# A change to a kernel

A Trainium2 kernel in Tile. Each change is traced through the code before it is run; then its result is given, and at the end why.

## The inputs

From the reference program:

~~~python
D_MODEL = 1024
BATCH = 1
SEQ = 512
DEPTH = 2
HEAD_DIM = 64
ATTN_GROUPS = ((128, 1), (512, 4), (2048, 16))
N_GROUPS = len(ATTN_GROUPS)
HEADS_PER_GROUP = 6
N_ATTN_HEADS = N_GROUPS * HEADS_PER_GROUP
ATTN_WIDTH = N_ATTN_HEADS * HEAD_DIM
ATTN_OUT_WIDTH = HEADS_PER_GROUP * HEAD_DIM
NUM_BUCKETS = 32
MAX_DISTANCE = 2048
RET_HEADS = 4
RET_QK_DIM = 256
RET_V_DIM = 2 * RET_QK_DIM
RET_QK_WIDTH = RET_HEADS * RET_QK_DIM
RET_V_WIDTH = RET_HEADS * RET_V_DIM
RET_CHUNK = 128
ROPE_BASE = 10000.0
D_FF = -(-8 * D_MODEL // (3 * 256)) * 256
ALPHA = (2 * DEPTH) ** 0.25
BETA = (8 * DEPTH) ** -0.25
LN_EPS = 1e-5
GN_EPS = 1e-5
SPLIT_SIZES = (ATTN_WIDTH, ATTN_WIDTH, ATTN_WIDTH,
               RET_QK_WIDTH, RET_QK_WIDTH, RET_V_WIDTH, RET_V_WIDTH,
               D_MODEL, D_MODEL)
IN_COLS = sum(SPLIT_SIZES)
SPLIT_POINTS = tuple(int(v) for v in np.cumsum(SPLIT_SIZES)[:-1])
kernel_name = "hybrid_dilated_attn_retention_deepnorm"
def setup_inputs(seed: int = 0) -> dict:
    key = jax.random.key(seed)
    ks = jax.random.split(key, 14)
    f32 = jnp.float32
    def nrm(k, shape, scale):
        return jax.random.normal(k, shape, f32) * scale
    return {
        "x": nrm(ks[0], (BATCH, SEQ, D_MODEL), 1.0),
        "rel_bias": nrm(ks[1], (NUM_BUCKETS, N_ATTN_HEADS), 0.2),
        "w_in": nrm(ks[2], (DEPTH, D_MODEL, IN_COLS), D_MODEL ** -0.5),
        "b_in": nrm(ks[3], (DEPTH, IN_COLS), 0.02),
        "w_attn_proj": nrm(ks[4], (DEPTH, ATTN_OUT_WIDTH, D_MODEL), BETA * ATTN_OUT_WIDTH ** -0.5),
        "w_ret_proj": nrm(ks[5], (DEPTH, RET_V_WIDTH, D_MODEL), BETA * RET_V_WIDTH ** -0.5),
        "w_out": nrm(ks[6], (DEPTH, D_MODEL, D_MODEL), BETA * D_MODEL ** -0.5),
        "ln1_g": 1.0 + nrm(ks[7], (DEPTH, D_MODEL), 0.02),
        "ln1_b": nrm(ks[8], (DEPTH, D_MODEL), 0.02),
        "w_ffn_gate": nrm(ks[9], (DEPTH, D_MODEL, D_FF), D_MODEL ** -0.5),
        "w_ffn_up": nrm(ks[10], (DEPTH, D_MODEL, D_FF), D_MODEL ** -0.5),
        "w_ffn_down": nrm(ks[11], (DEPTH, D_FF, D_MODEL), BETA * D_FF ** -0.5),
        "ln2_g": 1.0 + nrm(ks[12], (DEPTH, D_MODEL), 0.02),
        "ln2_b": nrm(ks[13], (DEPTH, D_MODEL), 0.02),
    }
def setup_inputs(seed=0):
    import zlib
    import numpy as np
    out = dict(_drawn_inputs(seed))
    spreads = {}
    factors = {'rel_bias': 8.0, 'b_in': 8.0}
    for name, (base, spread) in spreads.items():
        noise = np.random.default_rng([zlib.crc32(name.encode()), seed]).standard_normal(out[name].shape)
        drawn = base * np.exp(spread * noise) if base else spread * noise
        out[name] = __import__('jax').numpy.asarray(drawn.astype(out[name].dtype))
    for name, factor in factors.items():
        out[name] = (out[name] * factor).astype(out[name].dtype)
    return out
~~~

## The kernel

This version passes the check below.

~~~python
import math
from collections import deque
from contextlib import ExitStack
import numpy as np
import concourse.bass as bass
import concourse.tile as tile
from concourse import mybir
from concourse._compat import with_exitstack
F32 = mybir.dt.float32
F32R = mybir.dt.float32r
AF = mybir.ActivationFunctionType
ALU = mybir.AluOpType
PSUM = bass.MemoryType.PSUM
DRAM = bass.MemoryType.DRAM
P = 128
S = 512
D = 1024
KD = D // P
NI = S // P
DEPTH = 2
HD = 64
HPG = 6
NG = 3
GW = HPG * HD
AW = NG * GW
NB = 32
MAXD = 2048
RH = 4
RQ = 256
RV = 512
FF = 2816
COLS = 11648
C_QA, C_KA, C_VA = 0, AW, 2 * AW
C_QR = 3 * AW
C_KR = C_QR + RH * RQ
C_VR = C_KR + RH * RQ
C_GR = C_VR + RH * RV
C_GA = C_GR + RH * RV
C_GB = C_GA + D
ALPHA = (2 * DEPTH) ** 0.25
EPS = 1e-5
NEG = -1e30
L0, L1 = 383, 255
FPARTS = ((0, 6), (6, 14), (14, 22))
@with_exitstack
def hybrid_kernel(ctx, tc, x, rel_bias, w_in, b_in, w_attn_proj, w_ret_proj, w_out,
                  ln1_g, ln1_b, w_ffn_gate, w_ffn_up, w_ffn_down, ln2_g, ln2_b,
                  c_cos, c_sin, c_dec, c_hot, c_id, out):
    nc = tc.nc
    pe, act, dve, pool = nc.tensor, nc.scalar, nc.vector, nc.gpsimd
    keep = ctx.enter_context(tc.tile_pool(name="keep", bufs=1))
    rawp = ctx.enter_context(tc.tile_pool(name="rawp", bufs=3))
    wp = ctx.enter_context(tc.tile_pool(name="wp", bufs=5))
    opp = ctx.enter_context(tc.tile_pool(name="opp", bufs=12))
    wk = ctx.enter_context(tc.tile_pool(name="wk", bufs=4))
    sm = ctx.enter_context(tc.tile_pool(name="sm", bufs=4))
    bcp = ctx.enter_context(tc.tile_pool(name="bcp", bufs=2))
    drp = ctx.enter_context(tc.tile_pool(name="drp", bufs=1, space=DRAM))
    psm = ctx.enter_context(tc.tile_pool(name="psm", bufs=5, space=PSUM))
    psx = ctx.enter_context(tc.tile_pool(name="psx", bufs=3, space=PSUM))
    ident = keep.tile([P, P], F32, name="ident")
    cos = keep.tile([P, S], F32, name="cos")
    sin = keep.tile([P, S], F32, name="sin")
    mhalf = keep.tile([P, 1], F32, name="mhalf")
    xh = keep.tile([P, KD, S], F32R, name="xh")
    xl = keep.tile([P, KD, S], F32R, name="xl")
    yaT = keep.tile([P, NG, S], F32, name="yaT")
    dve.memset(mhalf, -0.5)
    def mm(ps, a, b, start, stop):
        pe.matmul(ps, lhsT=a, rhs=b, start=start, stop=stop)
    def mm3(ps, ah, al, bh, bl, start, stop):
        mm(ps, ah, bh, start, False)
        mm(ps, ah, bl, False, False)
        mm(ps, al, bh, False, stop)
    def psum_m():
        return psm.tile([P, S], F32, tag="mm", name="ps")
    def psum_x():
        return psx.tile([P, S], F32, tag="aux", name="px")
    def hilo(src, hi, lo):
        act.copy(out=hi, in_=src)
        dve.tensor_tensor(out=lo, in0=src, in1=hi.bitcast(F32), op=ALU.subtract)
    def raw_load(src, a, b):
        r = rawp.tile([P, 2048], F32, tag="raw", name="raw")
        v = r[:, : a * b].rearrange("p (a b) -> p a b", a=a)
        nc.sync.dma_start(v, src)
        return v
    def unit(v):
        a, b = v.shape[1], v.shape[2]
        h = wp.tile([P, 1024], F32R, tag="whi", name="whi")
        l = wp.tile([P, 1024], F32R, tag="wlo", name="wlo")
        h = h[:, : a * b].rearrange("p (a b) -> p a b", a=a)
        l = l[:, : a * b].rearrange("p (a b) -> p a b", a=a)
        hilo(v, h, l)
        return h, l
    def rows(w):
        return w.rearrange("(k p) c -> p k c", p=P)
    def slot(name="op"):
        return opp.tile([P, 2, S], F32R, tag="op", name=name)
    def bcast(src, n):
        b = bcp.tile([P, S], F32, tag="bc", name="bc")
        pool.dma_start(b[:, :n], src.partition_broadcast(P))
        return b[:, :n]
    def rstd_of(var):
        ve = sm.tile([P, 1], F32, tag="ve", name="ve")
        y = sm.tile([P, 1], F32, tag="ry", name="ry")
        t = sm.tile([P, 1], F32, tag="rt", name="rt")
        dve.tensor_scalar(ve, var, EPS, None, op0=ALU.add)
        pool.tensor_tensor(out=y, in0=ve, in1=mhalf, op=ALU.pow)
        dve.scalar_tensor_tensor(out=t, in0=y, scalar=ve, in1=y, op0=ALU.mult, op1=ALU.mult)
        dve.tensor_scalar(t, t, -0.5, 1.5, op0=ALU.mult, op1=ALU.add)
        dve.tensor_tensor(out=y, in0=y, in1=t, op=ALU.mult)
        return y
    def to_xT(src, i):
        def one(hf):
            px = psum_x()
            for d in range(4):
                pe.transpose(px[:, d * P:(d + 1) * P], src[:, (4 * hf + d) * P:(4 * hf + d + 1) * P], ident)
            pv = px.rearrange("p (d t) -> p d t", d=4)
            hilo(pv, xh[:, 4 * hf:4 * hf + 4, i * P:(i + 1) * P], xl[:, 4 * hf:4 * hf + 4, i * P:(i + 1) * P])
        return [lambda hf=hf: one(hf) for hf in range(2)]
    side, rate, credit = deque(), [1.0], [0.0]
    def tick():
        if side:
            credit[0] += rate[0]
            while side and credit[0] >= 1.0:
                credit[0] -= 1.0
                side.popleft()()
    def pace(ticks):
        rate[0], credit[0] = len(side) / ticks, 0.0
    def drain():
        while side:
            side.popleft()()
    def nothing():
        pass
    def wstat(u, cols, halves=False):
        ps = psum_m()
        h, l = u
        for k in range(KD):
            mm3(ps, h[:, k, cols], l[:, k, cols], xh[:, k], xl[:, k], k == 0, k == KD - 1)
            tick()
        return ps
    def wstat_halves(us):
        pss = [psum_m() for _ in us]
        for t in range(2):
            ts_ = slice(t * 256, (t + 1) * 256)
            for (h, l), ps in zip(us, pss):
                for k in range(KD):
                    mm3(ps[:, ts_], h[:, k], l[:, k], xh[:, k, ts_], xl[:, k, ts_], k == 0, k == KD - 1)
                    tick()
        return pss
    def xstat(units, n, st, evict, token_outer=False):
        ks = [(u, kk) for u in units for kk in range(u[0].shape[1])]
        nk = len(ks)
        def one(ps, j, i):
            (h, l), kk = ks[j]
            sh, sl = st(j, i)
            mm(ps, sh, h[:, kk], j == 0, False)
            mm(ps, sh, l[:, kk], False, False)
            mm(ps, sl, h[:, kk], False, j == nk - 1)
            tick()
        if token_outer:
            for i in range(NI):
                ps = psum_m()[:, :n]
                for j in range(nk):
                    one(ps, j, i)
                evict(i, ps)
        else:
            pss = [psum_m()[:, :n] for _ in range(NI)]
            for j in range(nk):
                for i in range(NI):
                    one(pss[i], j, i)
                    if j == nk - 1:
                        evict(i, pss[i])
    def x_tok(k, i):
        return xh[:, k, i * P:(i + 1) * P], xl[:, k, i * P:(i + 1) * P]
    def x_res(k, r):
        return xh[:, k, r::4], xl[:, k, r::4]
    nc.sync.dma_start(ident, c_id)
    with tc.tile_pool(name="init", bufs=1) as ip:
        xt = ip.tile([P, NI, D], F32, name="xt")
        for i in range(NI):
            nc.sync.dma_start(xt[:, i], x[i * P:(i + 1) * P])
        pool.dma_start(cos, c_cos)
        pool.dma_start(sin, c_sin)
        for i in range(NI):
            for f in to_xT(xt[:, i], i):
                f()
        hot = ip.tile([NB + 1, L0 + 2 * L1], F32, name="hot")
        tab = ip.tile([NB + 1, NG * HPG], F32, name="tab")
        bv = ip.tile([HPG, L0 + 2 * L1], F32, name="bv")
        pool.dma_start(hot, c_hot)
        dve.memset(tab[NB:NB + 1], NEG)
        pool.dma_start(tab[:NB], rel_bias)
        bias_d = drp.tile([HPG, L0 + 2 * L1], F32, name="bias_d")
        for g, (o, n) in enumerate(((0, L0), (L0, L1), (L0 + L1, L1))):
            px = psum_x()
            mm(px[:HPG, :n], tab[:, g * HPG:(g + 1) * HPG], hot[:, o:o + n], True, True)
            dve.tensor_copy(bv[:, o:o + n], px[:HPG, :n])
        pool.dma_start(bias_d, bv)
        bias_r = drp.tile([P, HPG * (L0 + 2 * L1)], F32, name="bias_r")
        pool.dma_start(bias_r, bias_d.rearrange("h n -> (h n)").partition_broadcast(P))
    spill = drp.tile([S, D], F32, name="spill")
    bflat = bias_r[:]
    def toeplitz(h, off, n):
        return bass.AP(tensor=bflat.tensor, offset=bflat.offset + h * (L0 + 2 * L1) + off + P - 1,
                       ap=[[HPG * (L0 + 2 * L1) - 1, P], [1, n]])
    def quarter_units(w, c0, n):
        units = []
        for kq in range(2):
            r = raw_load(w[:, 4 * kq:4 * kq + 4, c0:c0 + n], 4, n)
            units += [unit(r[:, 0:2]), unit(r[:, 2:4])]
        return units
    def attention_pair(hp, qk, v, yp, aw, bias):
        h0 = 2 * hp
        y = yp.tile([P, 2, NI, P], F32, tag="y", name="y", bufs=2)
        nm = sm.tile([P, 2, NI, 2], F32, tag="nm", name="nm", bufs=2)
        ls = sm.tile([P, 2, NI, 2], F32, tag="ls", name="ls", bufs=2)
        work = {}
        def scores(i, od, hh):
            pr, tk = slice(hh * HD, (hh + 1) * HD), slice(i * P, (i + 1) * P)
            px = psum_x()
            j0 = 1 if od == 0 and i == 0 else 0
            n0 = j0 * P
            if od == 0:
                mm(px[:, n0:2 * P], qk[0][pr, 0, tk], qk[0][pr, 1, (i - 1 + j0) * P:(i + 1) * P], True, True)
            else:
                for j in range(2):
                    mm(px[:, j * P:(j + 1) * P], qk[1 + j][pr, 0, tk], qk[1 + j][pr, 1, tk], True, True)
            s = aw.tile([P, 2 * P], F32, tag="s", name="s")
            m_, l_ = nm[:, od, i, hh:hh + 1], ls[:, od, i, hh:hh + 1]
            dve.tensor_tensor_reduce(out=s[:, n0:], in0=px[:, n0:2 * P], in1=bias[hh][:, od, n0:],
                                     scale=-1.0, scalar=3e38, op0=ALU.add, op1=ALU.min, accum_out=m_)
            act.activation(out=s[:, n0:], in_=s[:, n0:], func=AF.Exp, bias=m_, scale=-1.0, accum_out=l_)
            work[i, od, hh] = (px, s, j0)
        def turn(i, od, hh):
            px, s, j0 = work[i, od, hh]
            for j in range(j0, 2):
                pe.transpose(px[:, (2 + j) * P:(3 + j) * P], s[:, j * P:(j + 1) * P], ident)
            sT = aw.tile([P, 2 * P], F32, tag="sT", name="sT")
            act.copy(out=sT[:, j0 * P:], in_=px[:, (2 + j0) * P:])
            work[i, od, hh] = (px, sT, j0)
        def values(i, od, hh):
            px, sT, j0 = work.pop((i, od, hh))
            cs = slice((h0 + hh) * HD, (h0 + hh + 1) * HD)
            vs = (v[0][:, i - 1, cs] if i else None, v[0][:, i, cs]) if od == 0 else (v[1][:, i, cs], v[2][:, i, cs])
            for j in range(j0, 2):
                mm(px[:, :HD], sT[:, j * P:(j + 1) * P], vs[j], j == j0, j == 1)
            dve.tensor_copy(y[:, od, i, hh * HD:(hh + 1) * HD], px[:, :HD])
        fa = sm.tile([P, 2, NI, 2], F32, tag="fa", name="fa", bufs=2)
        def weigh():
            exd = drp.tile([S, 4], F32, tag="exd", name="exd", bufs=2)
            exd2 = drp.tile([S, 2], F32, tag="exd2", name="exd2", bufs=2)
            pk = sm.tile([P, NI, 4], F32, tag="pk", name="pk", bufs=2)
            pool.tensor_copy(pk[:, :, 0:2], nm[:, 1])
            pool.tensor_copy(pk[:, :, 2:4], ls[:, 1])
            pool.dma_start(exd.rearrange("(l r) c -> l r c", r=4), pk)
            qb = sm.tile([P, NI, 4], F32, tag="qb", name="qb", bufs=2)
            pool.dma_start(qb, exd.rearrange("(i p) c -> p i c", p=P))
            mn = sm.tile([P, NI, 2], F32, tag="mn", name="mn", bufs=2)
            ea = sm.tile([P, 2, NI, 2], F32, tag="ea", name="ea", bufs=2)
            wa = sm.tile([P, NI, 2], F32, tag="wa", name="wa", bufs=2)
            wb = sm.tile([P, NI, 2], F32, tag="wb", name="wb", bufs=2)
            ma, mb = nm[:, 0], qb[:, :, 0:2]
            dve.tensor_tensor(out=mn, in0=ma, in1=mb, op=ALU.min)
            dve.tensor_tensor(out=ea[:, 0], in0=mn, in1=ma, op=ALU.subtract)
            dve.tensor_tensor(out=ea[:, 1], in0=mn, in1=mb, op=ALU.subtract)
            act.activation(out=ea, in_=ea, func=AF.Exp)
            dve.tensor_tensor(out=wa, in0=ea[:, 0], in1=ls[:, 0], op=ALU.mult)
            dve.tensor_tensor(out=wb, in0=ea[:, 1], in1=qb[:, :, 2:4], op=ALU.mult)
            dve.tensor_tensor(out=wa, in0=wa, in1=wb, op=ALU.add)
            dve.reciprocal(out=wa, in_=wa)
            dve.tensor_tensor(out=wb, in0=ea[:, 1], in1=wa, op=ALU.mult)
            pool.dma_start(exd2.rearrange("(i p) c -> p i c", p=P), wb)
            pool.dma_start(fa[:, 1], exd2.rearrange("(l r) c -> l r c", r=4))
            dve.tensor_tensor(out=fa[:, 0], in0=ea[:, 0], in1=wa, op=ALU.mult)
        def scale(od):
            yv = y[:, od].rearrange("p i (h e) -> p i h e", h=2)
            pool.tensor_tensor(out=yv, in0=yv, in1=fa[:, od].unsqueeze(3).to_broadcast([P, NI, 2, HD]), op=ALU.mult)
        def place(od):
            px = psum_x()
            for i in range(NI):
                pe.transpose(px[:, i * P:(i + 1) * P], y[:, od, i], ident)
            if od == 0:
                act.copy(out=yaT[:, hp], in_=px)
            else:
                yr = yaT[:, hp].rearrange("p (l r) -> p r l", r=4)
                dve.tensor_tensor(out=yr, in0=yr, in1=px.rearrange("p (r l) -> p r l", r=4), op=ALU.add)
        blocks = [(i, od, hh) for i in range(NI) for od in range(2) for hh in range(2)]
        ops = []
        for t in range(len(blocks) + 2):
            for lag, f in ((2, values), (1, turn), (0, scores)):
                if 0 <= t - lag < len(blocks):
                    ops.append(lambda f=f, b=blocks[t - lag]: f(*b))
        ops.append(weigh)
        tail = [lambda: (scale(0), scale(1)), nothing, nothing, lambda: place(0), nothing, lambda: place(1)]
        return ops, tail
    for ly in range(DEPTH):
        w_l = rows(w_in[ly])
        b_l = b_in[ly]
        bT = sm.tile([P, COLS // P], F32, tag="bT", name="bT", bufs=2)
        braw = sm.tile([COLS // P, P], F32, tag="braw", name="braw", bufs=1)
        pool.dma_start(braw, b_l.rearrange("(a b) -> a b", b=P))
        def bias_cols(bT=bT, braw=braw):
            px = psum_x()
            pe.transpose(px[:, :COLS // P], braw, ident[:COLS // P, :COLS // P])
            dve.tensor_copy(bT, px[:, :COLS // P])
        side.append(bias_cols)
        def bcol(c):
            return bT[:, c // P:c // P + 1]
        heads = [{} for _ in range(RH)]
        def rotary(h):
            rot = []
            for c0 in (C_QR + h * RQ, C_KR + h * RQ):
                r = raw_load(w_l[:, :, c0:c0 + RQ], KD, RQ)
                prod = []
                for t in range(2):
                    ps = wstat(unit(r[:, :, t * P:(t + 1) * P]), slice(0, P))
                    pr = []
                    for tb in (cos, sin):
                        m = wk.tile([P, S], F32, tag="w2", name="rp")
                        dve.scalar_tensor_tensor(out=m, in0=ps, scalar=bcol(c0 + t * P), in1=tb, op0=ALU.add, op1=ALU.mult)
                        pr.append(m)
                    prod.append(pr)
                (t1c, t1s), (t2c, t2s) = prod
                pool.tensor_tensor(out=t1c, in0=t1c, in1=t2s, op=ALU.subtract)
                pool.tensor_tensor(out=t1s, in0=t1s, in1=t2c, op=ALU.add)
                pair = []
                for src in (t1c, t1s):
                    o_ = slot("rot")
                    hilo(src, o_[:, 0], o_[:, 1])
                    pair.append(o_)
                rot.append(pair)
            heads[h]["q"], heads[h]["k"] = rot
        def ret_values(h):
            c0 = C_VR + h * RV
            bb = bcast(b_l[c0:c0 + RV], RV)
            vr = [slot("vr") for _ in range(NI)]
            def ev(i, ps):
                t = wk.tile([P, S], F32, tag="w2", name="vt")
                dve.tensor_tensor(out=t, in0=ps, in1=bb, op=ALU.add)
                hilo(t, vr[i][:, 0], vr[i][:, 1])
            xstat(quarter_units(w_l, c0, RV), RV, x_tok, ev)
            heads[h]["v"] = vr
        with tc.tile_pool(name="attn", bufs=1) as ap_, tc.tile_pool(name="attw", bufs=3) as aw:
            v = []
            for g in range(NG):
                c0 = C_VA + g * GW
                vg = ap_.tile([P, NI, GW], F32, name=f"v{g}")
                bb = bcast(b_l[c0:c0 + GW], GW)
                def ev(i, ps, vg=vg, bb=bb):
                    dve.tensor_tensor(out=vg[:, i], in0=ps, in1=bb, op=ALU.add)
                xstat(quarter_units(w_l, c0, GW), GW, x_tok if g == 0 else x_res, ev, token_outer=(g == 0))
                if g == 0:
                    drain()
                v.append(vg)
            tail = []
            for hp in range(HPG // 2):
                bias = []
                for hh in range(2):
                    h = 2 * hp + hh
                    b = aw.tile([P, 2, 2 * P], F32, tag="bias", name="bias")
                    pool.dma_start(b[:, 0], toeplitz(h, 0, 2 * P))
                    pool.dma_start(b[:, 1, :P], toeplitz(h, L0, P))
                    pool.dma_start(b[:, 1, P:], toeplitz(h, L0 + L1, P))
                    bias.append(b)
                qk = []
                pace(2 * NG * KD)
                for g in range(NG):
                    c = g * GW + hp * P
                    r = rawp.tile([P, 2048], F32, tag="raw", name="raw")
                    r = r.rearrange("p (k q c) -> p k q c", k=KD, q=2)
                    nc.sync.dma_start(r[:, :, 0], w_l[:, :, C_QA + c:C_QA + c + P])
                    nc.sync.dma_start(r[:, :, 1], w_l[:, :, C_KA + c:C_KA + c + P])
                    t = opp.tile([P, 2, S], F32, tag="op", name="qk")
                    for j in range(2):
                        cc = (C_QA, C_KA)[j] + c
                        ps = wstat(unit(r[:, :, j]), slice(0, P))
                        o_, i_ = t[:, j], ps
                        if g:
                            o_ = o_.rearrange("p (r l) -> p r l", r=4)
                            i_ = i_.rearrange("p (l r) -> p r l", r=4)
                        dve.tensor_scalar(o_, i_, bcol(cc), (HD ** -0.5, 1.0)[j], op0=ALU.add, op1=ALU.mult)
                    qk.append(t)
                drain()
                ops, t_ = attention_pair(hp, qk, v, ap_, aw, bias)
                side.extend(ops[:16] + tail + ops[16:])
                tail = t_
            side.extend([nothing] * 14 + tail)
            pace(4 * KD + KD * NI)
            rotary(0)
            ret_values(0)
            drain()
        with tc.tile_pool(name="ret", bufs=1) as rp:
            acc = rp.tile([P, KD, S], F32, name="acc")
            wr_l = rows(w_ret_proj[ly])
            def ret_scores(h):
                dec = rp.tile([P, S], F32, tag="dec", name="dec", bufs=2)
                pool.dma_start(dec, c_dec[h])
                pa, pb, pc = slot("pa"), slot("pb"), slot("pc")
                spots = ((pa, 0), (pb, 0), (pc, 0), (pb, 384))
                heads[h]["p"] = spots
                def one(j):
                    n = S - j * P
                    ps = psum_x()[:, :n]
                    for d in range(2):
                        k_, q_ = heads[h]["k"][d], heads[h]["q"][d]
                        mm3(ps, k_[:, 0, j * P:(j + 1) * P], k_[:, 1, j * P:(j + 1) * P],
                            q_[:, 0, j * P:], q_[:, 1, j * P:], d == 0, d == 1)
                    t = wk.tile([P, S], F32, tag="w2", name="pt")
                    dve.tensor_tensor(out=t[:, :n], in0=ps, in1=dec[:, :n], op=ALU.mult)
                    sl, o = spots[j]
                    hilo(t[:, :n], sl[:, 0, o:o + n], sl[:, 1, o:o + n])
                return [lambda j=j: one(j) for j in range(NI)]
            def ret_outputs(h):
                ys = [rp.tile([P, RV], F32, tag="yb", name="yb", bufs=4) for _ in range(NI)]
                heads[h]["y"] = ys
                def one(i):
                    po = psum_x()
                    for j in range(i + 1):
                        sl, o = heads[h]["p"][j]
                        o += (i - j) * P
                        vr = heads[h]["v"][j]
                        mm3(po, sl[:, 0, o:o + P], sl[:, 1, o:o + P], vr[:, 0], vr[:, 1], j == 0, j == i)
                    st = sm.tile([P, 6], F32, tag="st", name="st")
                    mv = sm.tile([P, 2], F32, tag="mv", name="mv")
                    dve.bn_stats(out=st, in_=po)
                    dve.bn_aggr(out=mv, in_=st)
                    rs = rstd_of(mv[:, 1:2])
                    dve.tensor_scalar(ys[i], po, mv[:, 0:1], rs, op0=ALU.subtract, op1=ALU.mult)
                return [lambda i=i: one(i) for i in range(NI)]
            def ret_gates(h):
                c0 = C_GR + h * RV
                bb = bcast(b_l[c0:c0 + RV], RV)
                gs = [rp.tile([P, RV], F32, tag="gs", name="gs", bufs=4) for _ in range(NI)]
                def ev(i, ps):
                    dve.tensor_tensor(out=gs[i], in0=ps, in1=bb, op=ALU.add)
                    act.activation(out=gs[i], in_=gs[i], func=AF.Silu)
                xstat(quarter_units(w_l, c0, RV), RV, x_tok, ev)
                heads[h]["g"] = gs
            def ret_turn(h):
                ys, gs = heads[h]["y"], heads[h]["g"]
                for i in range(NI):
                    pool.tensor_tensor(out=ys[i], in0=ys[i], in1=gs[i], op=ALU.mult)
                yt = heads[h]["yt"] = []
                def one(t):
                    px = psum_x()
                    for i in range(NI):
                        pe.transpose(px[:, i * P:(i + 1) * P], ys[i][:, t * P:(t + 1) * P], ident)
                    o_ = slot("yt")
                    hilo(px, o_[:, 0], o_[:, 1])
                    yt.append(o_)
                return [lambda t=t: one(t) for t in range(NI)]
            def ret_proj_unit(h, d2):
                r = raw_load(wr_l[:, 4 * h:4 * h + 4, d2 * 512:(d2 + 1) * 512], 4, 512)
                return [unit(r[:, :, q * 256:(q + 1) * 256]) for q in range(2)]
            def ret_proj(h, u, e):
                ps = psum_m()
                cs = slice(e * P, (e + 1) * P)
                yt = heads[h]["yt"]
                for t in range(NI):
                    mm3(ps, u[0][:, t, cs], u[1][:, t, cs], yt[t][:, 0], yt[t][:, 1], t == 0, t == NI - 1)
                    tick()
                return ps
            def ret_proj_all(h):
                for d2 in range(2):
                    for q, u in enumerate(ret_proj_unit(h, d2)):
                        for e in range(2):
                            d = 4 * d2 + 2 * q + e
                            ps = ret_proj(h, u, e)
                            if h == 0:
                                act.copy(out=acc[:, d], in_=ps)
                            else:
                                dve.tensor_tensor(out=acc[:, d], in0=acc[:, d], in1=ps, op=ALU.add)
            for h in range(RH):
                if h:
                    side.extend([nothing] * 8 + ret_turn(h - 1))
                    pace(4 * KD)
                    rotary(h)
                    drain()
                    side.extend([nothing] * 2)
                    ops = ret_scores(h)
                    ret_proj_all(h - 1)
                    side.extend(ops)
                    pace(KD * NI)
                    ret_values(h)
                    drain()
                    side.extend(ret_outputs(h))
                else:
                    side.extend(ret_scores(h) + [nothing] * 2 + ret_outputs(h))
                pace(KD * NI)
                ret_gates(h)
                drain()
            side.extend([nothing] * 8 + ret_turn(RH - 1))
            ya = []
            for t in range(NG):
                o_ = slot("ya")
                hilo(yaT[:, t], o_[:, 0], o_[:, 1])
                ya.append(o_)
            wa_l = rows(w_attn_proj[ly])
            mg = []
            pace(4 * KD)
            for dp in range(KD // 2):
                ra = raw_load(w_l[:, :, C_GA + dp * 256:C_GA + (dp + 1) * 256], KD, 256)
                rb = raw_load(w_l[:, :, C_GB + dp * 256:C_GB + (dp + 1) * 256], KD, 256)
                sg = []
                for r, c in ((ra, C_GA), (rb, C_GB)):
                    for e in range(2):
                        ps = wstat(unit(r[:, :, e * P:(e + 1) * P]), slice(0, P))
                        t = wk.tile([P, S], F32, tag="w2", name="sg")
                        act.activation(out=t, in_=ps, func=AF.Sigmoid, bias=bcol(c + (2 * dp + e) * P))
                        sg.append(t)
                drain()
                ua = unit(raw_load(wa_l[:, :, dp * 256:(dp + 1) * 256], NG, 256))
                ur = unit(raw_load(wr_l[:, 4 * RH - 4:, dp * 256:(dp + 1) * 256], 4, 256))
                for e in range(2):
                    d = 2 * dp + e
                    cs = slice(e * P, (e + 1) * P)
                    ps = psum_m()
                    for t in range(NG):
                        mm3(ps, ua[0][:, t, cs], ua[1][:, t, cs], ya[t][:, 0], ya[t][:, 1], t == 0, t == NG - 1)
                    sa, sb = sg[e], sg[2 + e]
                    dve.tensor_tensor(out=sa, in0=sa, in1=ps, op=ALU.mult)
                    ps = ret_proj(RH - 1, ur, e)
                    dve.tensor_tensor(out=acc[:, d], in0=acc[:, d], in1=ps, op=ALU.add)
                    pool.tensor_tensor(out=sb, in0=sb, in1=acc[:, d], op=ALU.mult)
                    dve.tensor_tensor(out=sa, in0=sa, in1=sb, op=ALU.add)
                    o_ = slot("mg")
                    hilo(sa, o_[:, 0], o_[:, 1])
                    mg.append(o_)
        with tc.tile_pool(name="fin", bufs=1) as fp:
            xt = fp.tile([P, NI, D], F32, name="xtok")
            res = x if ly == 0 else spill
            pool.dma_start(xt, res.rearrange("(i p) d -> p i d", p=P))
            stats = [fp.tile([P, 2, 6], F32, tag=f"stats{i}", name="stats") for i in range(NI)]
            def ln_par(gsrc, bsrc):
                g_ = fp.tile([P, D], F32, tag="lng", name="lng")
                b_ = fp.tile([P, D], F32, tag="lnb", name="lnb")
                pool.dma_start(g_, gsrc.partition_broadcast(P))
                pool.dma_start(b_, bsrc.partition_broadcast(P))
                return g_, b_
            def norm(i, g_, b_):
                xi = xt[:, i]
                mv = sm.tile([P, 2], F32, tag="mv", name="mv")
                dve.bn_aggr(out=mv, in_=stats[i])
                rs = rstd_of(mv[:, 1:2])
                dve.scalar_tensor_tensor(out=xi, in0=xi, scalar=mv[:, 0:1], in1=g_, op0=ALU.subtract, op1=ALU.mult)
                dve.scalar_tensor_tensor(out=xi, in0=xi, scalar=rs, in1=b_, op0=ALU.mult, op1=ALU.add)
            def residual(i, hf, ps, first, last):
                o_ = xt[:, i, hf * 512:(hf + 1) * 512]
                if first:
                    dve.scalar_tensor_tensor(out=o_, in0=o_, scalar=ALPHA, in1=ps, op0=ALU.mult, op1=ALU.add)
                else:
                    dve.tensor_tensor(out=o_, in0=o_, in1=ps, op=ALU.add)
                if last:
                    dve.bn_stats(out=stats[i][:, hf], in_=o_)
            g_, b_ = ln_par(ln1_g[ly], ln1_b[ly])
            wo_l = rows(w_out[ly])
            def m_tok(k, i):
                return mg[k][:, 0, i * P:(i + 1) * P], mg[k][:, 1, i * P:(i + 1) * P]
            rate[0], credit[0] = 0.5, 0.0
            for hf in range(2):
                def evo(i, ps, hf=hf):
                    residual(i, hf, ps, True, True)
                    if hf == 1:
                        norm(i, g_, b_)
                        if i == 0:
                            side.extend([nothing] * 5)
                        side.extend([nothing] * 2 + to_xT(xt[:, i], i))
                xstat(quarter_units(wo_l, hf * 512, 512), 512, m_tok, evo, token_outer=(hf == 1))
            g2, b2 = ln_par(ln2_g[ly], ln2_b[ly])
            wg_l, wu_l, wd_l = rows(w_ffn_gate[ly]), rows(w_ffn_up[ly]), rows(w_ffn_down[ly])
            for part, (f0, f1) in enumerate(FPARTS):
                ht = []
                for fpair in range(f0 // 2, f1 // 2):
                    rg = raw_load(wg_l[:, :, fpair * 256:(fpair + 1) * 256], KD, 256)
                    ru = raw_load(wu_l[:, :, fpair * 256:(fpair + 1) * 256], KD, 256)
                    early = None
                    if fpair == 0:
                        early = wstat_halves([unit(r[:, :, e * P:(e + 1) * P]) for e in range(2) for r in (rg, ru)])
                    for e in range(2):
                        cs = slice(e * P, (e + 1) * P)
                        pg = early[2 * e] if early else wstat(unit(rg[:, :, cs]), slice(0, P))
                        t = wk.tile([P, S], F32, tag="w2", name="sl")
                        act.activation(out=t, in_=pg, func=AF.Silu)
                        pu = early[2 * e + 1] if early else wstat(unit(ru[:, :, cs]), slice(0, P))
                        dve.tensor_tensor(out=t, in0=t, in1=pu, op=ALU.mult)
                        o_ = slot("ht")
                        hilo(t, o_[:, 0], o_[:, 1])
                        ht.append(o_)
                    drain()
                def h_tok(k, i, ht=ht):
                    return ht[k][:, 0, i * P:(i + 1) * P], ht[k][:, 1, i * P:(i + 1) * P]
                last = part == len(FPARTS) - 1
                rate[0], credit[0] = 0.5, 0.0
                for hf in range(2):
                    units = []
                    for a in range(f0, f1, 4):
                        n = min(4, f1 - a)
                        r = raw_load(wd_l[:, a:a + n, hf * 512:(hf + 1) * 512], n, 512)
                        units += [unit(r[:, q:q + 2]) for q in range(0, n, 2)]
                    def evd(i, ps, hf=hf, part=part, last=last):
                        residual(i, hf, ps, part == 0, last)
                        if last and hf == 1:
                            norm(i, g2, b2)
                            if ly == DEPTH - 1:
                                nc.sync.dma_start(out[i * P:(i + 1) * P], xt[:, i])
                            else:
                                pool.dma_start(spill[i * P:(i + 1) * P], xt[:, i])
                                if i == 0:
                                    side.extend([nothing] * 5)
                                side.extend([nothing] * 2 + to_xT(xt[:, i], i))
                    xstat(units, 512, h_tok, evd, token_outer=(last and hf == 1))
def _bucket(dist):
    me = NB // 2
    large = me + (np.log(np.maximum(dist, me) / me) / np.log(MAXD / me) * (NB - me)).astype(np.int32)
    return np.where(dist < me, dist, np.minimum(large, NB - 1)).astype(np.int32)
def _constants():
    half = RQ // 2
    pos = np.arange(S, dtype=np.float32)
    inv = np.float32(10000.0) ** (-np.arange(half, dtype=np.float32) / np.float32(half))
    ang = (inv[:, None] * pos[None]).astype(np.float32)
    n = np.arange(S)[None, :] - np.arange(P)[:, None]
    dec = np.zeros((RH, P, S), np.float32)
    for h in range(RH):
        lg = math.log(1.0 - 2.0 ** (-5.0 - h))
        dec[h] = np.where(n >= 0, np.exp(lg * np.maximum(n, 0)), 0.0) * RQ ** -0.5
    hot = np.zeros((NB + 1, L0 + 2 * L1), np.float32)
    i0 = np.arange(L0)
    rel0 = 255 - i0
    b0 = np.where((rel0 >= 0) & (rel0 <= 128), _bucket(np.clip(rel0, 0, 128)), NB)
    i1 = np.arange(L1)
    rel1 = 127 - i1
    bk = _bucket(np.maximum(rel1, 0) * 4)
    b1 = np.where(rel1 >= 0, bk, NB)
    b2 = np.where((rel1 >= 0) & (rel1 % 4 == 0), bk, NB)
    hot[b0, i0] = 1.0
    hot[b1, L0 + i1] = 1.0
    hot[b2, L0 + L1 + i1] = 1.0
    return {"cos": np.cos(ang).astype(np.float32), "sin": np.sin(ang).astype(np.float32), "dec": dec,
            "hot": hot, "id": np.eye(P, dtype=np.float32)}
_INS = ["x", "rel_bias", "w_in", "b_in", "w_attn_proj", "w_ret_proj", "w_out", "ln1_g", "ln1_b",
        "w_ffn_gate", "w_ffn_up", "w_ffn_down", "ln2_g", "ln2_b"]
def kernel(**inputs):
    import concourse.bacc as bacc
    from concourse.bass_utils import run_bass_kernel_spmd
    nc = bacc.Bacc("TRN2", target_bir_lowering=False, num_devices=1)
    arrays, args = {}, []
    for name in _INS:
        a = np.ascontiguousarray(inputs[name])
        if name == "x":
            a = a.reshape(S, D)
        arrays[f"in_{name}"] = a
    for name, a in _constants().items():
        arrays[f"const_{name}"] = np.ascontiguousarray(a)
    for name, a in arrays.items():
        args.append(nc.dram_tensor(name, a.shape, mybir.dt.from_np(a.dtype), kind="ExternalInput").ap())
    args.append(nc.dram_tensor("out", (S, D), F32, kind="ExternalOutput").ap())
    with tile.TileContext(nc) as tc:
        hybrid_kernel(tc, *args)
    r = run_bass_kernel_spmd(nc, [arrays], core_ids=[0])
    return r.results[0]["out"].reshape(1, S, D)
~~~

## The check

Each version is built for the chip and then run in the instruction-level simulator with its race detector on. The run must end, and the outputs must be finite and agree with the reference within bounds. A version can fail by a data race, a semaphore race, a deadlock, NaN or inf, wrong values, a read of memory that it has not written, or a refusal by the build. The simulator fills memory that was never written with NaN and refuses most reads of bytes that still belong to an earlier tile. Tile gives a tile its slot at its first write; tiles of one tag take their slots in the order in which the code first writes them, while other ready work may be reordered; a deadlock over slots is found when the kernel is built.

## Change 1, to the kernel above

~~~diff
--- before.py
+++ after.py
@@ -41,6 +41,7 @@
 EPS = 1e-5
 NEG = -1e30
 L0, L1 = 383, 255
+LAG = (1, 2)
 FPARTS = ((0, 6), (6, 14), (14, 22))
 @with_exitstack
 def hybrid_kernel(ctx, tc, x, rel_bias, w_in, b_in, w_attn_proj, w_ret_proj, w_out,
@@ -52,12 +53,12 @@
     rawp = ctx.enter_context(tc.tile_pool(name="rawp", bufs=3))
     wp = ctx.enter_context(tc.tile_pool(name="wp", bufs=5))
     opp = ctx.enter_context(tc.tile_pool(name="opp", bufs=12))
-    wk = ctx.enter_context(tc.tile_pool(name="wk", bufs=4))
+    wk = ctx.enter_context(tc.tile_pool(name="wk", bufs=7))
     sm = ctx.enter_context(tc.tile_pool(name="sm", bufs=4))
     bcp = ctx.enter_context(tc.tile_pool(name="bcp", bufs=2))
     drp = ctx.enter_context(tc.tile_pool(name="drp", bufs=1, space=DRAM))
-    psm = ctx.enter_context(tc.tile_pool(name="psm", bufs=5, space=PSUM))
-    psx = ctx.enter_context(tc.tile_pool(name="psx", bufs=3, space=PSUM))
+    psm = ctx.enter_context(tc.tile_pool(name="psm", bufs=4, space=PSUM))
+    psx = ctx.enter_context(tc.tile_pool(name="psx", bufs=4, space=PSUM))
     ident = keep.tile([P, P], F32, name="ident")
     cos = keep.tile([P, S], F32, name="cos")
     sin = keep.tile([P, S], F32, name="sin")
@@ -216,36 +217,46 @@
         nm = sm.tile([P, 2, NI, 2], F32, tag="nm", name="nm", bufs=2)
         ls = sm.tile([P, 2, NI, 2], F32, tag="ls", name="ls", bufs=2)
         work = {}
-        def scores(i, od, hh):
-            pr, tk = slice(hh * HD, (hh + 1) * HD), slice(i * P, (i + 1) * P)
+        def scores(i, od):
+            tk = slice(i * P, (i + 1) * P)
             px = psum_x()
             j0 = 1 if od == 0 and i == 0 else 0
-            n0 = j0 * P
+            prs = [slice(hh * HD, (hh + 1) * HD) for hh in range(2)]
             if od == 0:
-                mm(px[:, n0:2 * P], qk[0][pr, 0, tk], qk[0][pr, 1, (i - 1 + j0) * P:(i + 1) * P], True, True)
+                for hh, pr in enumerate(prs):
+                    mm(px[:, (2 * hh + j0) * P:(2 * hh + 2) * P], qk[0][pr, 0, tk],
+                       qk[0][pr, 1, (i - 1 + j0) * P:(i + 1) * P], True, True)
             else:
                 for j in range(2):
-                    mm(px[:, j * P:(j + 1) * P], qk[1 + j][pr, 0, tk], qk[1 + j][pr, 1, tk], True, True)
-            s = aw.tile([P, 2 * P], F32, tag="s", name="s")
-            m_, l_ = nm[:, od, i, hh:hh + 1], ls[:, od, i, hh:hh + 1]
-            dve.tensor_tensor_reduce(out=s[:, n0:], in0=px[:, n0:2 * P], in1=bias[hh][:, od, n0:],
-                                     scale=-1.0, scalar=3e38, op0=ALU.add, op1=ALU.min, accum_out=m_)
-            act.activation(out=s[:, n0:], in_=s[:, n0:], func=AF.Exp, bias=m_, scale=-1.0, accum_out=l_)
-            work[i, od, hh] = (px, s, j0)
-        def turn(i, od, hh):
-            px, s, j0 = work[i, od, hh]
-            for j in range(j0, 2):
-                pe.transpose(px[:, (2 + j) * P:(3 + j) * P], s[:, j * P:(j + 1) * P], ident)
-            sT = aw.tile([P, 2 * P], F32, tag="sT", name="sT")
-            act.copy(out=sT[:, j0 * P:], in_=px[:, (2 + j0) * P:])
-            work[i, od, hh] = (px, sT, j0)
-        def values(i, od, hh):
-            px, sT, j0 = work.pop((i, od, hh))
-            cs = slice((h0 + hh) * HD, (h0 + hh + 1) * HD)
-            vs = (v[0][:, i - 1, cs] if i else None, v[0][:, i, cs]) if od == 0 else (v[1][:, i, cs], v[2][:, i, cs])
-            for j in range(j0, 2):
-                mm(px[:, :HD], sT[:, j * P:(j + 1) * P], vs[j], j == j0, j == 1)
-            dve.tensor_copy(y[:, od, i, hh * HD:(hh + 1) * HD], px[:, :HD])
+                    for hh, pr in enumerate(prs):
+                        mm(px[:, (2 * hh + j) * P:(2 * hh + j + 1) * P], qk[1 + j][pr, 0, tk], qk[1 + j][pr, 1, tk], True, True)
+            s = wk.tile([P, 2, 2 * P], F32, tag="w2", name="s")
+            pv = px.rearrange("p (h k) -> p h k", h=2)
+            n0 = j0 * P
+            for hh in range(2):
+                m_, l_ = nm[:, od, i, hh:hh + 1], ls[:, od, i, hh:hh + 1]
+                dve.tensor_tensor_reduce(out=s[:, hh, n0:], in0=pv[:, hh, n0:], in1=bias[hh][:, od, n0:],
+                                         scale=-1.0, scalar=3e38, op0=ALU.add, op1=ALU.min, accum_out=m_)
+                act.activation(out=s[:, hh, n0:], in_=s[:, hh, n0:], func=AF.Exp, bias=m_, scale=-1.0, accum_out=l_)
+            work[i, od] = (s, j0)
+        def turn(i, od):
+            s, j0 = work[i, od]
+            px = psum_x()
+            pv = px.rearrange("p (h k) -> p h k", h=2)
+            for hh in range(2):
+                for j in range(j0, 2):
+                    pe.transpose(pv[:, hh, j * P:(j + 1) * P], s[:, hh, j * P:(j + 1) * P], ident)
+            sT = wk.tile([P, 2, 2 * P], F32, tag="w2", name="sT")
+            act.copy(out=sT[:, :, j0 * P:], in_=pv[:, :, j0 * P:])
+            work[i, od] = (px, sT, j0)
+        def values(i, od):
+            px, sT, j0 = work.pop((i, od))
+            for hh in range(2):
+                cs = slice((h0 + hh) * HD, (h0 + hh + 1) * HD)
+                vs = (v[0][:, i - 1, cs] if i else None, v[0][:, i, cs]) if od == 0 else (v[1][:, i, cs], v[2][:, i, cs])
+                for j in range(j0, 2):
+                    mm(px[:, hh * HD:(hh + 1) * HD], sT[:, hh, j * P:(j + 1) * P], vs[j], j == j0, j == 1)
+            dve.tensor_copy(y[:, od, i], px[:, :P])
         fa = sm.tile([P, 2, NI, 2], F32, tag="fa", name="fa", bufs=2)
         def weigh():
             exd = drp.tile([S, 4], F32, tag="exd", name="exd", bufs=2)
@@ -285,10 +296,10 @@
             else:
                 yr = yaT[:, hp].rearrange("p (l r) -> p r l", r=4)
                 dve.tensor_tensor(out=yr, in0=yr, in1=px.rearrange("p (r l) -> p r l", r=4), op=ALU.add)
-        blocks = [(i, od, hh) for i in range(NI) for od in range(2) for hh in range(2)]
+        blocks = [(i, od) for i in range(NI) for od in range(2)]
         ops = []
-        for t in range(len(blocks) + 2):
-            for lag, f in ((2, values), (1, turn), (0, scores)):
+        for t in range(len(blocks) + LAG[1]):
+            for lag, f in ((LAG[1], values), (LAG[0], turn), (0, scores)):
                 if 0 <= t - lag < len(blocks):
                     ops.append(lambda f=f, b=blocks[t - lag]: f(*b))
         ops.append(weigh)
@@ -383,7 +394,7 @@
                     qk.append(t)
                 drain()
                 ops, t_ = attention_pair(hp, qk, v, ap_, aw, bias)
-                side.extend(ops[:16] + tail + ops[16:])
+                side.extend(ops[:10] + tail + ops[10:])
                 tail = t_
             side.extend([nothing] * 14 + tail)
             pace(4 * KD + KD * NI)
@@ -412,7 +423,7 @@
                     hilo(t[:, :n], sl[:, 0, o:o + n], sl[:, 1, o:o + n])
                 return [lambda j=j: one(j) for j in range(NI)]
             def ret_outputs(h):
-                ys = [rp.tile([P, RV], F32, tag="yb", name="yb", bufs=4) for _ in range(NI)]
+                ys = []
                 heads[h]["y"] = ys
                 def one(i):
                     po = psum_x()
@@ -426,6 +437,7 @@
                     dve.bn_stats(out=st, in_=po)
                     dve.bn_aggr(out=mv, in_=st)
                     rs = rstd_of(mv[:, 1:2])
+                    ys.append(wk.tile([P, RV], F32, tag="w2", name="yb"))
                     dve.tensor_scalar(ys[i], po, mv[:, 0:1], rs, op0=ALU.subtract, op1=ALU.mult)
                 return [lambda i=i: one(i) for i in range(NI)]
             def ret_gates(h):
~~~

### Trace

1. Hunks in order.
   - `LAG = (1, 2)`: the same lags 2/1/0 as before, now by name.
   - Pools: `wk` goes 4 to 7 buffers of tag `w2`, `psm` 5 to 4 banks, `psx` 3 to 4.
   - `scores/turn/values` handle both heads: one `px` for the two heads' scores, a second for transposes and values; `s` and `sT` become [P,2,256] tiles of `w2`.
   - `blocks` falls from 16 to 8.
   - The tail splice moves from 16 to 10.
   - `yb` moves from `rp` to `w2`, made inside `one(i)`.

2. Space. PSUM is 4+4 = 8 banks, the full eight. In SBUF, `wk` gains 3×2048 = 6144 bytes per partition. In the attention phase `attw` loses `s` and `sT`, 2×3×1024 = 6144 bytes, so that sum is unchanged. The retention pool loses 8192. The `fin` pool is about 24 KiB against 32 KiB left for attention, so it is not the peak. This closes.

3. Four `psm` banks. `xstat` takes `pss = [psum_m()[:, :n] for _ in range(NI)]`, which is 4. `wstat_halves` takes 4, and each is evicted before the later users need it. The gate section takes one at a time. At dp=2, e=1 the 13th `op` tile waits for `ya` and `yt` to finish in dp=3. Those matmuls need dp=3's four `sg` slots plus the held `sa`, 5 of 7, and their PSUM tiles are evicted into `sa` or `acc` without needing `op`. No cycle.

4. Indices at i=0, od=0. `j0=1`: the score matmuls write columns 128:256 and 384:512, and `pv[:, hh, 128:]` reads exactly those. `s[:, hh, 128:]` is written, transposed to `pv[:, hh, 128:256]` and copied to `sT[:, :, 128:]`; `values` uses only j=1. No unwritten column is read. At i=2, od=1, j0=0 and all 512 columns are written. `values` writes columns 0:64 and 64:128, and `y[:, od, i]` takes 128 columns. This agrees.

5. Accumulation bits. In `scores` every matmul is its own start/stop group, so hh=1 clearing bits costs hh=0 nothing. In `values`, head 0 finishes j=0,1 before head 1's start. Data remains. This closes.

6. Side queue. There are 8 blocks, t=0..9, so 24 ops plus `weigh` is 25. The second and third pairs queue 31, the last with 14+6 more, 51 over 64 ticks. Values of the final block precede `weigh`. The preceding pair's tail uses its own closed-over `y` and `fa`, two buffers each. This closes.

7. `w2` in attention. After `scores(t)` the live tiles are `s(t)` and `sT(t-1)`; `turn` also holds two. Rotary holds up to four `rp`. That is 6 of 7 in code order, so no slot cycle. `psx` holds at most the transposed `px` and the next scores `px`.

8. `yb` in `w2`: can rotary(1) block for ever? Four `yb` are live. The q half writes t1c, t1s and t2c, making 7. t2s then needs a `w2` slot back, that of a `yb` or of t2c. `side.extend([nothing] * 8 + ret_turn(h - 1))` has 12 items at 12/32 = 0.375 per tick, so the transposes are popped at ticks 24, 27, 30 and 32, while t2s is traced after tick 16. In code order t2s precedes the release.

9. Following step 8. The transposes read `ys` after `pool.tensor_tensor(out=ys[i], ...)`, which depends only on `ys` and `gs`. They need `px`. Their evictions write `yt` of tag `op`, which must follow q's `rot` tiles, which need t2s. So no `px` can be freed before t2s is written. For a `yb` to come back before t2s, all four `px` must be held together, and `psx` has exactly 4, all free once `ret_outputs` has drained. The k matmuls around them need `psum_m`: q t=1, k t=0 and k t=1, 3 of 4. Other ready work may be reordered, so the transposes can run and release the `yb`, or the add of t2c into t1s can run and release t2c, and t2s proceeds. Tight, but no cycle. Heads 2 and 3 repeat it.

10. Last head. The fourth `sg` follows tick 32, by which the twelfth item has been popped (32×0.375 = 12). `ya` takes 3 `op` slots and `yt` 4, within 12. This closes.

11. The shared scores bank. New lines: `for hh, pr in enumerate(prs): mm(px[:, (2 * hh + j0) * P:...], qk[0][pr, 0, tk], ...)`. For hh=0 the operands start at partition 0 with K=64; for hh=1 at partition 64 with K=64. These are different row tiles of the array. Both outputs cover PSUM partitions 0..127 of the one bank `px`, in disjoint columns. For od=1 the loop alternates hh inside j: rows 0, 64, 0, 64, four matmuls of 128 columns into that bank.

12. Does anything order the pairs? Each reads only `qk`, and none reads another's output, so no semaphore comes between them. They have only queue order on TensorE. The Trainium skill's TensorE page says matmuls in distinct row groups run concurrently, starting about 4 ns apart; completion in issue order does not stop that overlap. Its PSUM page says two TensorE writes from different row tiles of one tiling mode into one bank and quadrant raise `PSUM_COLLISION`, with error 1004 at four or more fp32 columns each, and that software must order them. Disjoint columns do not help, since the rule is by bank and quadrant.

13. Does Tile add the order? It serialises same-bank pairs of different engines within a tile; for two TensorE instructions it gives queue order only, and a PSUM tile of its own for each row tile keeps their writes apart. The earlier code had that: each `(i, od, hh)` called `psum_x()`. The change removes it. Transposes and value matmuls use K=128 and wait on copied data, so they do not add to this fault.

14. Remaining accesses. `pv[:, hh]` is read by VectorE with bias from SBUF, one PSUM input. The two heads' reads follow both heads' matmuls, and PE against DVE on the bank is ordered. The ScalarE `Exp` works in place on disjoint halves. GpSimd touches `ys` in SBUF only. These close.

15. Weighing. Slots, space, indices and accumulation hold. The tight slot chain of step 9 closes on four `psx` banks. The fault met first is the first scores pair of the first attention block: two row tiles writing one bank with nothing between them, repeated for every block. The forecast is a PSUM bank conflict. The doubt is whether the race detector reports two writes of one engine; if it does not, the values themselves would come out right.

Verdict before the run: it fails with a data race (chance of passing: 36 in 100).

### Result

The version failed with a data race.

~~~text
PsumBankConflict: PSUM bank conflict (core 0): PE WRITE(px_800) and the earlier PE WRITE(px_800) both use PSUM bank 4, partitions 0-31, and nothing orders them: the earlier instruction is PE instruction #475 and engine PE is only synchronized with PE instructions through #396. PSUM collision: two Tensor Engine matmuls from different row tiles (stationary operands at SBUF partitions 0 and 64, tiling mode 64x128) write the same PSUM bank quadrant (partitions 0-127 and 0-127) without ordering. The PE array runs different row tiles of one tiling mode concurrently; on trn2 this is NRT error 1004 (PSUM_COLLISION) at 4 or more fp32 columns per matmul and silently wrong sums at 1-2 columns.
Prior Instruction I-801 :  PE Matmult out=[dt.float32@px_800_set+128:[[512, 128], [1, 128]]] in=[dt.float32@qk_584_set+512:[[1024, 64], [1, 128]], dt.float32@qk_584_set:[[1024, 64], [1, 128]]] start_tensor_calc=True stop_tensor_calc=True tile_size=(64, 128) tile_position=(0, 0) 
Current Instruction I-802 :  PE Matmult out=[dt.float32@px_800_set+384:[[512, 128], [1, 128]]] in=[dt.float32@qk_584_set+66048:[[1024, 64], [1, 128]], dt.float32@qk_584_set+65536:[[1024, 64], [1, 128]]] start_tensor_calc=True stop_tensor_calc=True tile_size=(64, 128) tile_position=(64, 0)  update:S[PE_49]+=8
~~~

## Trying a fix

Steps 11 to 13 found this fault. `I-801` writes `px_800` from column 128 with operands at partition 0; `I-802` writes the same bank from column 384 with operands at partition 64, unordered. A repair gives each head's score matmuls their own PSUM tile.

~~~diff
--- before.py
+++ after.py
@@ -220,21 +220,20 @@
         def scores(i, od):
             tk = slice(i * P, (i + 1) * P)
-            px = psum_x()
+            pxs = [psum_x() for _ in range(2)]
             j0 = 1 if od == 0 and i == 0 else 0
             prs = [slice(hh * HD, (hh + 1) * HD) for hh in range(2)]
             if od == 0:
                 for hh, pr in enumerate(prs):
-                    mm(px[:, (2 * hh + j0) * P:(2 * hh + 2) * P], qk[0][pr, 0, tk],
+                    mm(pxs[hh][:, j0 * P:2 * P], qk[0][pr, 0, tk],
                        qk[0][pr, 1, (i - 1 + j0) * P:(i + 1) * P], True, True)
             else:
                 for j in range(2):
                     for hh, pr in enumerate(prs):
-                        mm(px[:, (2 * hh + j) * P:(2 * hh + j + 1) * P], qk[1 + j][pr, 0, tk], qk[1 + j][pr, 1, tk], True, True)
+                        mm(pxs[hh][:, j * P:(j + 1) * P], qk[1 + j][pr, 0, tk], qk[1 + j][pr, 1, tk], True, True)
             s = wk.tile([P, 2, 2 * P], F32, tag="w2", name="s")
-            pv = px.rearrange("p (h k) -> p h k", h=2)
             n0 = j0 * P
             for hh in range(2):
                 m_, l_ = nm[:, od, i, hh:hh + 1], ls[:, od, i, hh:hh + 1]
-                dve.tensor_tensor_reduce(out=s[:, hh, n0:], in0=pv[:, hh, n0:], in1=bias[hh][:, od, n0:],
+                dve.tensor_tensor_reduce(out=s[:, hh, n0:], in0=pxs[hh][:, n0:2 * P], in1=bias[hh][:, od, n0:],
                                          scale=-1.0, scalar=3e38, op0=ALU.add, op1=ALU.min, accum_out=m_)
                 act.activation(out=s[:, hh, n0:], in_=s[:, hh, n0:], func=AF.Exp, bias=m_, scale=-1.0, accum_out=l_)
~~~

Two live PSUM tiles never share a bank, so the heads' row tiles no longer meet; within one head both matmuls use the same row tile. In code order the auxiliary pool holds one transpose tile plus two score tiles, three of four, and `place` adds one only between scores. Values and `w2` use stay as they were. The remaining risk is a later fault hidden by this early one, such as the tight `yb` chain under a changed schedule. Chance of passing: 87 in 100.

The patched version passed the check.

The run confirms that one PSUM tile per head removes the conflict, and that the rest of change 1, the `yb` chain included, builds and gives values within bounds; the patched version was not run on a chip. The patch cures the fault. It gives up the shared scores bank: a block now takes three `psx` tiles instead of two.

## Why change 1 failed

The rule comes from the message and the Trainium skill's PSUM page: two TensorE writes from different row tiles of one tiling mode may not use one PSUM bank and quadrant unordered. In the original kernel one `psum_x()` per `(i, od, hh)` kept the two heads in separate banks.

By the PSUM page a chip is harmed too: error 1004 at four or more fp32 columns, and these matmuls write at least 128.

The trace in hindsight. The forecast was right, and by the real cause. Steps 11 and 12 decided it, and step 13 rightly adds that Tile leaves such a pair to queue order. Step 3 overstates one need, which does not change the verdict: the last matmuls that read `ya` write a `psm` tile and do not wait for the fourth `sg` slot of dp=3. Were all four slots and the held `sa` needed, the original kernel, with four `w2` buffers, could not have been built.

Recount of the main numbers: 6144 bytes gained and lost in attention, 25, 31 and 51 queue items, 12/32 = 0.375 with pops at ticks 24, 27, 30 and 32, the eighth `w2` tile at t2s. All agree.

The result settles step 15's doubt: the checker does report two writes of one engine. The failing version was also built, so the tight slot chain of step 9 made no build deadlock. The patched version keeps that chain and passed, which bears out the values as well.

To carry over. When a change packs matmuls whose operands start at different partitions (here 0 and 64, K=64) into one PSUM tile, check that different row tiles of one tiling mode write different banks or different quadrants, or that a wait or an explicit drain orders their writes; in Tile, give each row tile its own PSUM tile. Disjoint columns and queue order do not order the writes.
